# A change to a kernel

A Trainium2 kernel in raw Bass. Each change is traced through the code before it is run; then its result is given, and at the end why.

## The inputs

From the reference program:

~~~python
D_MODEL = 1024
BATCH = 1
SEQ = 512
DEPTH = 1
HEAD_DIM = 64
N_HEADS = 8
N_KV_HEADS = 2
GROUP = N_HEADS // N_KV_HEADS
WINDOW = 128
BLOCK = 128
ATTN_SCALE = HEAD_DIM ** -0.5
ATTN_WIDTH = N_HEADS * HEAD_DIM
KV_WIDTH = N_KV_HEADS * HEAD_DIM
CONV_GROUPS = 8
CONV_WIDTH = CONV_GROUPS * 64
CONV_K = 3
IN_WIDTH = ATTN_WIDTH + 2 * KV_WIDTH + 3 * CONV_WIDTH + 2 * D_MODEL
D_FF = 2816
FFN_CONV_K = 3
NORM_EPS = 1e-5
DEPTH_2 = 2
CHUNK = 64
MIX_WIDTH = D_MODEL
ATT_HEADS = 8
ATT_HEAD_DIM = 64
ATT_WIDTH = ATT_HEADS * ATT_HEAD_DIM
LEFT_CHUNKS = 8
BAND = (LEFT_CHUNKS + 1) * CHUNK
REL_CLIP = 256
RET_HEADS = 4
RET_HEAD_DIM = 128
RET_WIDTH = RET_HEADS * RET_HEAD_DIM
SPLIT_WIDTHS = (ATT_WIDTH, ATT_WIDTH, ATT_WIDTH, ATT_WIDTH,
                RET_WIDTH, RET_WIDTH, RET_WIDTH, RET_WIDTH)
IN_WIDTH_2 = sum(SPLIT_WIDTHS)
EPS = 1e-6
ROPE_BASE = 10000.0
NEG_INF = -1e30
_drawn_inputs = setup_inputs
def setup_inputs(seed=0):
    out = dict(first_inputs(seed))
    for name, value in second_inputs(seed + 1).items():
        if name != "x":
            out[name + "_2"] = value
    return out
def setup_inputs(seed=0):
    import zlib
    import numpy as np
    out = dict(_drawn_inputs(seed))
    spreads = {}
    factors = {'sinks': 7.599, 'ffn_norm': 2.922, 'rel_bias_2': 8.0, 'final_gain_2': 2.867}
    for name, (base, spread) in spreads.items():
        noise = np.random.default_rng([zlib.crc32(name.encode()), seed]).standard_normal(out[name].shape)
        drawn = base * np.exp(spread * noise) if base else spread * noise
        out[name] = __import__('jax').numpy.asarray(drawn.astype(out[name].dtype))
    for name, factor in factors.items():
        out[name] = (out[name] * factor).astype(out[name].dtype)
    return out
~~~

## The kernel

This version passes the check below. Parts that the changes do not touch are left out, as marked.

~~~python
import numpy as np
import concourse.bass as bass
from concourse import mybir
from contextlib import ExitStack
def block_then_hybrid_layers(
    nc, x, mix_norm, w_in, b_in, sinks, conv_w, w_attn_branch, w_conv_branch, w_out, ffn_norm, w_up,
    ffn_conv_w, w_down, final_norm, positions_2, norm_gain_2, w_in_2, w_out_2, rel_rev, final_gain_2,
    const_a, const_d, out,
):
    F32 = mybir.dt.float32
    F32R = mybir.dt.float32r
    I32 = mybir.dt.int32
    ALU = mybir.AluOpType
    ACT = mybir.ActivationFunctionType
    class Counter:
        def __init__(self, sem):
            self.sem, self.n = sem, 0
    class Line(Counter):
        def __init__(self, sem):
            super().__init__(sem)
            self.items, self.past = [], {}
        def put(self, ins, after, done, step):
            need = {}
            for tok in flat(after):
                src, val = tok
                if val > self.past.get(src, 0):
                    need[src] = max(val, need.get(src, 0))
            self.past.update(need)
            if done is not None:
                done.n += step
            self.items.append(([(s.sem, v) for s, v in need.items()], ins, done, step))
            return (done, done.n) if done is not None else None
        def play(self, e):
            for waits, ins, done, step in self.items:
                for sem, val in waits:
                    e.wait_ge(sem, val)
                i = ins(e)
                if done is not None:
                    i.then_inc(done.sem, step)
    def flat(toks):
        if toks is None:
            return
        if isinstance(toks, tuple) and len(toks) == 2 and isinstance(toks[0], Counter):
            yield toks
            return
        for t in toks:
            yield from flat(t)
    ctx = ExitStack()
    with ctx:
        sem = lambda n: ctx.enter_context(nc.semaphore(n))
        PE, DV, AC, PO, SP = (Line(sem("s_" + n)) for n in ("pe", "dve", "act", "pool", "sp"))
        top = [(nc.sbuf_base + 31) // 32 * 32]
        limit = nc.sbuf_usable_end // 32 * 32
        def at(name, floats, off, dt=F32):
            assert off + 4 * floats <= limit, (name, off + 4 * floats, limit)
            return nc.alloc_sbuf_tensor_at(name, [128, floats], dt, offset=off)
        def sb(name, floats, dt=F32):
            off = top[0]
            top[0] += (4 * floats + 31) // 32 * 32
            return at(name, floats, off, dt)
        NRAW, NW = 3, 4
        RAW = sb("raw", NRAW * 1024)
        WHI = sb("whi", NW * 1024, F32R)
        WLO = sb("wlo", NW * 1024, F32R)
        H = sb("h", 4096)
        x0_off = top[0]
        X0H, X0L = sb("x0h", 4096, F32R), sb("x0l", 4096, F32R)
        x1_off = top[0]
        X1H, X1L = sb("x1h", 4096, F32R), sb("x1l", 4096, F32R)
        XTM = at("xtm", 4096, x1_off)
        RB = sb("rb", 512)
        CA = sb("ca", 200)
        ones_off = top[0]
        ONESR = sb("ones", 128, F32R)
        FOLD = at("fold", 128, ones_off)
        COLS = sb("cols", 288)
        STAT = sb("stat", 272)
        SMX = sb("smx", 64)
        ROT = sb("rot", 1024)
        DEC = sb("dec", 2048)
        TMP = sb("tmp", 3072)
        pool_off = top[0]
        def pool_plan(prefix, plan):
            off, got = pool_off, []
            for name, floats, dt in plan:
                got.append(at(prefix + name, floats, off, dt))
                off += (4 * floats + 31) // 32 * 32
            return got
        XMH, XML, PA, PTA, ZC, ROWS, RX, MASK, PDA, PXA = pool_plan("a_", [
            ("xmh", 4096, F32R), ("xml", 4096, F32R), ("p", 1024, F32), ("pt", 2048, F32R),
            ("zc", 514 * 2 + 512 * 2, F32), ("rows", 384, F32),
            ("rx", 512, F32), ("mask", 256, F32), ("pd", 1024, F32), ("px", 2048, F32)])
        _, UB, CB = pool_plan("f_", [("sums", 2048, F32), ("u", 4 * 514, F32), ("c", 4 * 512, F32)])
        SETS, PB, PTB, S2, MB, PD, PX = pool_plan("b_", [
            ("sets", 8192, F32R), ("p", 2560, F32), ("pt", 2560, F32R),
            ("s2", 1024, F32), ("m", 512, F32), ("pd", 1280, F32), ("px", 1280, F32)])
        MB2 = at("mb2", 512, x1_off + 4 * (4096 + 4 * 512))
        SUMS = at("sums", 1024, pool_off)
        SQ = at("sq", 1024, pool_off + 4 * 1024)
        NRM = at("nrm", 96, pool_off + 4 * 4096)
        RB2 = at("rb2", 512, x1_off + 4 * (4096 + 5 * 512))
        RC = at("rc", 512, x1_off + 4 * (4096 + 6 * 512))
        RS = at("rs", 512, x1_off + 4 * (4096 + 7 * 512))
        GAIN = at("gain", 1024, x0_off)
        OUTB = at("outb", 4096, x0_off + 4 * 4096)
        DIAG = at("diag", 1024, pool_off + 4 * 4608, F32R)
        YB = at("yb", 512, pool_off - 4 * 512)
        PS = [ctx.enter_context(nc.psum_tensor(f"ps{i}", [128, 512], F32)) for i in range(8)]
        bank_free = {i: [] for i in range(8)}
        def claim(bank):
            free, bank_free[bank] = bank_free[bank], None
            assert free is not None, bank
            return free
        ONES = ONESR[:, :].bitcast(F32)
        IDENT = CA[:, 0:128]
        MASKN = MASK[:, :]
        INVF = CA[:, 128:129]
        SGN = CA[:, 129:130]
        TWOPI = CA[:, 130:131]
        AHEAD = CA[:, 131:195]
        TURN = [part * 2.0 ** (-12 * i - 12) for i, part in enumerate((0x28B, 0xE60, 0xDB9, 0x391, 0x054))]
        def f32(ap):
            return ap.bitcast(F32)
        def act(o, i, func=ACT.Copy, scale=1.0, bias=None, accum=None, after=()):
            kw = {"scale": scale}
            if bias is not None:
                kw["bias"] = bias
            if accum is not None:
                kw["accum_out"] = accum
            return AC.put(lambda e: e.activation(o, i, func, **kw), after, AC, 1)
        def tt(o, a, b, op, after=(), on=DV):
            return on.put(lambda e: e.tensor_tensor(o, a, b, op), after, on, 1)
        def stt(o, a, s, b, op0, op1, after=()):
            return DV.put(lambda e: e.scalar_tensor_tensor(o, a, s, b, op0, op1), after, DV, 1)
        def ts(o, a, s1, s2, op0, op1=None, after=(), on=DV):
            if op1 is None:
                return on.put(lambda e: e.tensor_scalar(o, a, s1, None, op0), after, on, 1)
            return on.put(lambda e: e.tensor_scalar(o, a, s1, s2, op0, op1), after, on, 1)
        def copy(o, a, after=(), on=DV):
            return on.put(lambda e: e.tensor_copy(o, a), after, on, 1)
        def ttr(o, a, b, op0, op1, init, accum, after=()):
            return DV.put(lambda e: e.tensor_tensor_reduce(o, a, b, 1.0, init, op0, op1, accum), after, DV, 1)
        def blocks(o, i, after=()):
            return DV.put(lambda e: e.transpose(o, i), after, DV, 1)
        def add_up(o, i, after=()):
            return DV.put(lambda e: e.tensor_reduce(o, i, mybir.AxisListType.X, ALU.add), after, DV, 1)
        def memset(o, v, after=(), on=PO):
            return on.put(lambda e: e.memset(o, v), after, on, 1)
        def mm(o, l, r, start, stop, after=(), mark=False):
            return PE.put(lambda e: e.matmul(o, l, r, start=start, stop=stop), after, PE if mark else None, 1)
        def tr(o, i, ident, after=(), mark=False):
            return PE.put(lambda e: e.transpose(o, i, ident), after, PE if mark else None, 1)
        def dma(o, i, done, after=(), on=None):
            return (on or SP).put(lambda e: e.dma_start(o, i), after, done, 16)
        agenda, step_no, n_prod = {}, [0], [0]
        def later(n, work):
            agenda.setdefault(step_no[0] + n, []).append(work)
        def begin(work):
            n = next(work, None)
            if n is not None:
                later(n, work)
        def step():
            step_no[0] += 1
            for work in agenda.pop(step_no[0], []):
                begin(work)
        def hook():
            n_prod[0] += 1
            if n_prod[0] % 8 == 0:
                step()
        def at_once(work):
            for _ in work:
                pass
        def halves_later(hi, lo, src, after, free=()):
            th = act(hi, src, after=[after, free])
            yield 1
            return th, tt(lo, src, f32(hi), ALU.subtract, after=[after, th, free])
        class Slots:
            def __init__(self, aps, ids=None, free=None):
                self.aps, self.i = aps, -1
                self.ids = range(len(aps)) if ids is None else ids
                self.free = [[] for _ in aps] if free is None else free
            def take(self):
                self.i += 1
                k = self.ids[self.i % len(self.ids)]
                free, self.free[k] = self.free[k], None
                assert free is not None
                return k, self.aps[k], free
        def cols(n, used=[0]):
            used[0] += n
            assert used[0] <= 272
            return STAT[:, used[0] - n:used[0]]
        plan = []
        def kview(w):
            return w.rearrange("(k p) c -> p k c", p=128)
        def plan_fm(w, m, k0=0, nk=8, on_pool=False):
            plan.append(([(0, nk, kview(w)[:, k0:k0 + nk, 128 * m:128 * m + 128])], nk, 128, on_pool))
        def plan_tm(w, k0, c0, nk, n):
            plan.append(([(0, nk, kview(w)[:, k0:k0 + nk, c0:c0 + n])], nk, n, False))
        raw_sems = [Counter(sem(f"s_raw{i}")) for i in range(NRAW)]
        class Stream:
            def __init__(self):
                self.n_dma = self.n_split = self.n_take = 0
                self.raw, self.lo_read, self.hi, self.lo, self.done = {}, {}, {}, {}, {}
            def load(self):
                i = self.n_dma
                if i >= len(plan):
                    return
                self.n_dma += 1
                parts, nk, nc_, _ = plan[i]
                base = 1024 * (i % NRAW)
                for k0, k1, src in parts:
                    dst = RAW[:, base + k0 * nc_:base + k1 * nc_].rearrange("p (k c) -> p k c", c=nc_)
                    self.raw[i] = dma(dst, src, raw_sems[i % NRAW], after=self.lo_read.get(i - NRAW, ()))
            def split(self):
# ... lines 215 to 217 left out
                self.n_split += 1
                parts, nk, nc_, on_pool = plan[i]
                n = nk * nc_
                raw = RAW[:, 1024 * (i % NRAW):1024 * (i % NRAW) + n]
                hi = WHI[:, 1024 * (i % NW):1024 * (i % NW) + n]
# ... lines 223 to 225 left out
                yield 1
                self.lo[i] = tt(lo, raw, f32(hi), ALU.subtract, after=[self.raw[i], free, self.hi[i]],
                                on=PO if on_pool else DV)
                self.lo_read[i] = self.lo[i]
                self.load()
            def split_in_two(self, cut):
                i, self.n_split = self.n_split, self.n_split + 1
                b, w = 1024 * (i % NRAW), 1024 * (i % NW)
                spans = [(0, cut), (cut, 1024)]
                th = [act(WHI[:, w + a:w + e], RAW[:, b + a:b + e], after=self.raw[i]) for a, e in spans]
                tl = [tt(WLO[:, w + a:w + e], RAW[:, b + a:b + e], f32(WHI[:, w + a:w + e]), ALU.subtract,
                         after=[self.raw[i], t]) for (a, e), t in zip(spans, th)]
                self.lo_read[i] = tl[1]
                self.load()
                return th, tl
            def take(self):
                i = self.n_take
                self.n_take += 1
                nk, nc_ = plan[i][1:3]
                b = 1024 * (i % NW)
                v = lambda t: t[:, b:b + nk * nc_].rearrange("p (k c) -> p k c", c=nc_)
                return i, v(WHI), v(WLO)
        W = Stream()
# ... lines 249 to 266 left out
            def __init__(self, hi, lo):
                self.hi = hi[:, :].rearrange("p (k c) -> p k c", c=512)
                self.lo = lo[:, :].rearrange("p (k c) -> p k c", c=512)
                self.th, self.tl = {}, {}
            def ks(self, a, b, w0=0):
                return [(w0 + k - a, self, k) for k in range(a, b)]
# ... lines 273 to 275 left out
        T = Slots([TMP[:, 512 * i:512 * i + 512] for i in range(5)])
        def tiles(a):
            return a.rearrange("p (t c) -> p t c", c=128)
        def rsqrt_of(src, n, scale, eps, after, on=DV, c=None, read=None):
            c = cols(3 * n) if c is None else c
            v, y, a = c[:, 0:n], c[:, n:2 * n], c[:, 2 * n:3 * n]
# ... lines 282 to 298 left out
        def make_diag(r, after):
            c = cols(8)
            rh, rl = c[:, 0:4], c[:, 4:8]
            t = copy(rh.bitcast(F32R), r, after=after)
            t = tt(rl, r, rh, ALU.subtract, after=t)
            for i, part in enumerate((rh, rl)):
                d = tiles(DIAG[:, 512 * i:512 * i + 512])
                t = tt(d, IDENT.unsqueeze(1).broadcast_to([128, 4, 128]), part.unsqueeze(2).broadcast_to([128, 4, 128]),
                       ALU.mult, after=[t, diag_free])
            return t
        def spread_rows(dst, tdiag, bank, free=()):
            mm(PS[bank][:, :], ONESR[:, :], DIAG[:, 0:512], True, False, after=[tdiag, t_ones, claim(bank)])
            tp = mm(PS[bank][:, :], ONESR[:, :], DIAG[:, 512:1024], False, True, mark=True)
            diag_free[:] = [tp]
            ta = act(dst, PS[bank][:, :], after=[tp, free])
            bank_free[bank] = [ta]
            return ta
        def token_sums(n, bank):
            turned = blocks(SQ[:, 0:512 * n], SUMS[:, 0:512 * n], after=[sums_tok[i] for i in range(n)])
            part = SUMS[:, 0:16 * n]
            t = add_up(part, SQ[:, 0:512 * n].rearrange("p (j b) -> p j b", b=32), after=turned)
            yield
            o = PS[bank][:, 0:16 * n]
            yield o, mm(o, FOLD[:, :], part, True, True, after=[t, va["fold"], claim(bank)], mark=True)
        def spread(dst, r, after):
            return blocks(dst.rearrange("p (j b) -> p j b", b=32), r.unsqueeze(2).broadcast_to([128, 16, 32]), after)
        def by_token(r, after):
            o = cols(4)
            for i in range(4):
                t = act(o[32 * i:32 * i + 32, :], r[32 * i:32 * i + 32, i::4], after=after)
            return o, t
# ... lines 330 to 359 left out
        PARTS = [(0, 6), (6, 14), (14, 22)]
# ... lines 361 to 407 left out
        for _ in range(NRAW - 3):
            W.load()
        act(COLS[:, 280:281], ONES[:, 0:1], after=t_ones)
        MIX = lambda k: COLS[:, k:k + 1]
        BCOL = lambda m: COLS[:, 8 + m:9 + m]
        FFN = lambda k: COLS[:, 42 + k:43 + k]
        FIN = lambda k: COLS[:, 50 + k:51 + k]
        NG2 = lambda k: COLS[:, 66 + k:67 + k]
        CONV = lambda k, j: COLS[:, 74 + 4 * k + j:75 + 4 * k + j]
        QB = lambda j: COLS[:, 218 + j:219 + j]
        HB = lambda j: COLS[:, 222 + j:223 + j]
        FG = lambda k: COLS[:, 238 + k:239 + k]
        SINK, NSINK = COLS[:, 264:272], COLS[:, 272:280]
        def FCONV(k, f):
            i = 44 * k + f
            i = 90 + i if i < 128 else 86 + i - 128
            return COLS[:, i:i + 1]
        def busy(n):
            for _ in range(n):
                mm(PS[7][:, 0:128], ONES[:, :], ONES[:, :], True, True, after=t_ones)
        busy(9)
        tv = tr(PS[0][:, 0:8], rows[0][0:8, :], IDENT[0:8, 0:8], after=[t_mix, t_id], mark=True)
        t_mix = copy(COLS[:, 0:8], PS[0][:, 0:8], after=tv)
        bank_free[0] = [t_mix]
        def vectors_to_columns():
            free = claim(7)
            for i, n, c0 in ((1, 82, 8), (2, 128, 90)):
                tv = tr(PS[7][:, c0:c0 + n], rows[i][0:n, :], IDENT[0:n, 0:n], after=[t_rows, t_id, free], mark=True)
            t = copy(COLS[:, 8:218], PS[7][:, 8:218], after=tv)
            bank_free[7] = [t]
            t = ts(COLS[:, 218:222], COLS[:, 8:12], -0.125, None, ALU.mult, after=t)
            ts(COLS[:, 222:238], COLS[:, 26:42], 0.5, None, ALU.mult)
            tt(COLS[:, 238:246], COLS[:, 50:58], COLS[:, 58:66], ALU.mult)
            return ts(NSINK, SINK, -1.0, None, ALU.mult, after=t_snk)
# ... lines 442 to 452 left out
            def low():
                X0.tl[k] = stt(lo, PS[bank][:, :], MIX(k), f32(hi), ALU.mult, ALU.subtract, after=[tp, X0.th[k]])
# ... lines 455 to 460 left out
            def rest():
                h_tok[k] = act(Hk(k), PS[bank][:, :], after=[X0.tl[k]])
                bank_free[bank] = [X0.tl[k], h_tok[k]]
# ... lines 464 to 489 left out
        for t in range(4):
# ... lines 491 to 493 left out
            else:
                t_sq.append(act(o, o, ACT.Square, accum=s, after=[t_xtr]))
        t_xdead = [t_xtr, t_sq]
        rb = {}
        class Banks:
            def __init__(self, ids):
                self.ids, self.i = ids, -1
            def next(self):
                self.i += 1
                return self.ids[self.i % len(self.ids)]
        def scaled(bank, tok):
            k, t, free = T.take()
            a = tt(t, PS[bank][:, :], RB[:, :], ALU.mult, after=[tok, rb["rb"], free])
            bank_free[bank] = [a]
            return k, t, a
        def proj(evac):
            bank = banks.next()
            tok = product(W.take(), bank, X0.ks(0, 8), True, True, last=True)
            begin(evac(bank, tok))
            begin(W.split())
# ... lines 514 to 526 left out
        def backwards(a):
            return tiles(a)[:, :, ::-1]
        def rows_of(e):
            return slice(64 * e, 64 * e + 64), slice(64 - 64 * e, 128 - 64 * e)
        QS = [X1H[:, 512 * h:512 * h + 512] for h in range(8)]
        KH = [X1L[:, 512 * g:512 * g + 512] for g in range(2)]
        KL = [X1L[:, 1024 + 512 * g:1536 + 512 * g] for g in range(2)]
        VV = X1L[:, 2048:3072].rearrange("p (g b c) -> p g b c", g=2, c=128)
        qk_tok, vv_tok = {}, []
        def double_k(khs, kls, t, bias, after, free):
            toks, own = [], []
            for e in range(2):
                r, o = rows_of(e)
                b = None if bias is None else bias[r, :]
                fn = ACT.Copy if bias is None else ACT.Identity
                own.append(act(khs[e][r, :], t[r, :], fn, bias=b, after=[after, free]))
                toks.append([act(khs[e][o, :], t[r, :], fn, bias=b, after=[after, free])])
            yield 1
            for e in range(2):
                r, o = rows_of(e)
                for dst in (r, o):
                    a = [after, own[e], free]
                    if bias is None:
                        tl = tt(kls[e][dst, :], t[r, :], f32(khs[e][r, :]), ALU.subtract, after=a)
                    else:
                        tl = stt(kls[e][dst, :], t[r, :], bias[r, :], f32(khs[e][r, :]), ALU.add, ALU.subtract, after=a)
                toks[e].append(tl)
            return toks
        def stack_q(qs, t, bias, after, free):
            toks = []
            for e in range(2):
                r, o = rows_of(e)
                fn, b = (ACT.Copy, None) if bias is None else (ACT.Identity, bias[r, :])
                toks.append([act(qs[e][r, :], t[r, :], fn, bias=b, after=[after, free])])
            yield 1
            for e in range(2):
                r, o = rows_of(e)
                a = [after, toks[e], free]
                if bias is None:
                    tl = tt(qs[e][o, :], t[r, :], f32(qs[e][r, :]), ALU.subtract, after=a)
                else:
                    tl = stt(qs[e][o, :], t[r, :], bias[r, :], f32(qs[e][r, :]), ALU.add, ALU.subtract, after=a)
                toks[e].append(tl)
            return toks
        def evac_k(bank, tok):
            k, t, a = scaled(bank, tok)
            yield 1
            qk_tok["k"] = yield from double_k(KH, KL, t, BCOL(4), [a, va["cols"]], t_xdead)
            T.free[k] = qk_tok["k"]
        def evac_v(bank, tok):
            k, t, a = scaled(bank, tok)
            yield 1
            a = act(t, t, ACT.Identity, bias=BCOL(5), after=[a, va["cols"]])
            yield 4
            free = claim(5)
            for b in range(4):
                tp = tr(PS[5][:, 128 * b:128 * b + 128], t[:, 128 * b:128 * b + 128], IDENT,
                        after=[a, free], mark=b == 3)
            T.free[k] = [tp]
            yield 1
            src = PS[5][:, :].rearrange("p (b g d) -> p g b d", b=4, g=2)
            for g in range(2):
                th = act(VV[:, g, :, 0:64], src[:, g, :, :], after=[tp, t_xdead])
            yield 1
            for g in range(2):
                tl = tt(VV[:, g, :, 64:128], src[:, g, :, :], f32(VV[:, g, :, 0:64]), ALU.subtract, after=[tp, th])
            vv_tok.extend([th, tl])
            bank_free[5] = [th, tl]
        def evac_q(j):
            def go(bank, tok):
                k, t, free = T.take()
                a = stt(t, PS[bank][:, :], -0.125, RB[:, :], ALU.mult, ALU.mult, after=[tok, rb["rb"], free])
                bank_free[bank] = [a]
                yield 1
                toks = yield from stack_q(QS[2 * j:2 * j + 2], t, QB(j), [a, va["cols"]], t_xdead)
                qk_tok[2 * j], qk_tok[2 * j + 1] = toks
                T.free[k] = toks
            return go
        pa, pta = Slots([PA[:, :]]), Slots([PTA[:, 0:1024], X1L[:, 3072:4096]])
        pt_lo = Slots([PTA[:, 1024:2048]])
        smx = Slots([SMX[:, 32 * i:32 * i + 32] for i in range(2)])
        att_done = []
        pxa = Slots([PXA[:, 0:1024], PXA[:, 1024:2048]])
        pda_free, spot_a_free = [[]], [[], []]
        SPOT_A = [nc.dram_tensor(f"turned_a{i}", (128, 1024), F32).ap() for i in range(2)]
        def unit_a(g, n):
            c0 = 128 if n == 0 else 0
            kts = [1] if n == 0 else [0, 1]
            outs, ends, free = [], [], {3: claim(3), 4: claim(4)}
            for i in range(4):
                h, bank = 4 * g + i, 3 + i // 2
                o = PS[bank][:, 256 * (i % 2) + c0:256 * (i % 2) + 256]
                q = QS[h][:, 128 * n:128 * n + 128]
                keys = slice(128 * (n - 1) + c0, 128 * (n + 1))
                mm(o, q, KH[g][:, keys], True, False, after=[qk_tok[h], qk_tok["k"][g], free[bank]])
                tp = mm(o, q, KL[g][:, keys], False, True, mark=i % 2 == 1)
                outs.append(o)
                ends += [tp, tp] if i % 2 else []
            yield 1
            ks, s, sfree = smx.take()
            mn, nm, rs, es, den, rd = (s[:, 4 * i:4 * i + 4] for i in range(6))
            _, p_all, pfree = pa.take()
            ps = [p_all[:, 256 * i + c0:256 * i + 256] for i in range(4)]
            for i, o in enumerate(outs):
# ... lines 631 to 636 left out
            for i in range(4):
                t_e = act(ps[i], ps[i], ACT.Exp, scale=-1.0, bias=nm[:, i:i + 1], accum=rs[:, i:i + 1], after=t_nm)
            t_es = act(es, es, ACT.Exp, after=t_d)
            yield 1
            t_den = tt(den, rs, es, ALU.add, after=[t_e, t_es])
            t_rd = DV.put(lambda e: e.reciprocal(rd, den), t_den, DV, 1)
            t_p = [act(ps[i], ps[i], scale=rd[:, i:i + 1], after=t_rd) for i in range(4)]
            smx.free[ks] = t_p
            yield 1
            nk = len(kts)
            pd = PDA[:, 0:512 * nk].rearrange("p (d k i c) -> p k i d c", d=4, k=nk, i=4)
            for j, kt in enumerate(kts):
                tb = blocks(pd[:, j], p_all.rearrange("p (i k d c) -> p k i d c", i=4, k=2, d=4)[:, kt], after=[t_p, pda_free[0]])
            pa.free[0] = [tb]
            u = (2 * n + g) % 2
            spot = SPOT_A[u][:, 0:512 * nk]
            t_out = dma(spot, PDA[:, 0:512 * nk], d_po, after=[tb, spot_a_free[u]])
            pda_free[0] = [t_out]
            yield 2
            kx, px, xfree = pxa.take()
            px = px[:, 0:512 * nk]
            back = spot.rearrange("(j p) (d x) -> d p j x", j=4, d=4)
            for d in range(4):
                t_px = dma(px[32 * d:32 * d + 32, :].rearrange("p (j x) -> p j x", j=4), back[d], d_px[kx],
                           after=[t_out, xfree])
            spot_a_free[u] = [t_px]
            yield 4
            kh, hi, hi_free = pta.take()
            hi = hi[:, 0:512 * nk]
            th = act(hi, px, after=[t_px, hi_free, t_xdead])
            yield 1
            _, lo, lo_free = pt_lo.take()
            lo = lo[:, 0:512 * nk]
            tl = tt(lo, px, f32(hi), ALU.subtract, after=[t_px, th, lo_free])
            pxa.free[kx] = [th, tl]
            yield 3
            o, free = PS[6 + u], claim(6 + u)
            by_q = lambda a, j: a.rearrange("p (q x) -> p q x", q=4)[:, :, 128 * j:128 * j + 128]
            for j, kt in enumerate(kts):
                v = VV[:, g, n - 1 + kt, :]
                mm(o[:, :], v, by_q(hi, j), j == 0, False, after=[vv_tok, th, free])
                tp = mm(o[:, :], v, by_q(lo, j), False, j == nk - 1, after=tl, mark=j == nk - 1)
            pta.free[kh] = pt_lo.free[0] = [tp]
            yield 1
            k, t, free = T.take()
            top_, bot = (o[r, :].rearrange("p (q j e c) -> p e j q c", q=4, e=2, c=32) for r in
                         (slice(0, 64), slice(64, 128)))
            other = t[:, 0:256].rearrange("p (j q c) -> p j q c", j=2, q=4)
            full_ = t[:, 256:512].rearrange("p (j q c) -> p j q c", j=2, q=4)
            full = t[:, 256:512].rearrange("p (j c) -> p j c", c=128)
            c1 = act(other[0:64], bot[:, 0], after=[tp, free])
            c2 = act(other[64:128], top_[:, 1], after=[tp, free])
            yield 1
            a1 = tt(full_[0:64], top_[:, 0], other[0:64], ALU.add, after=[c1, c2])
            a2 = tt(full_[64:128], bot[:, 1], other[64:128], ALU.add, after=[c2])
            bank_free[6 + u] = [a1, a2]
            yield 1
            blk = slice(128 * n, 128 * n + 128)
            toks = yield from halves_later(XM.hi[:, 2 * g:2 * g + 2, blk], XM.lo[:, 2 * g:2 * g + 2, blk], full, [a1, a2])
            T.free[k] = list(toks)
            for j in (2 * g, 2 * g + 1):
                XM.th.setdefault(j, []).append(toks[0])
                XM.tl.setdefault(j, []).append(toks[1])
            att_done.append(tp)
        zs = Slots([ZC[:, 514 * i:514 * i + 514] for i in range(2)])
        ccs = Slots([ZC[:, 1028 + 512 * i:1540 + 512 * i] for i in range(2)])
        t_pad = [memset(z[:, 0:2], 0.0) for z in zs.aps]
        conv = {}
        def conv_taps(c, z, w, after, free):
            t1 = act(c, z[:, 2:514], scale=w[2], after=[after, free])
            yield 1
            t2 = stt(c, z[:, 1:513], w[1], c, ALU.mult, ALU.add, after=[after, t1])
            return [t1, stt(c, z[:, 0:512], w[0], c, ALU.mult, ALU.add, after=t2)]
        def evac_cx(j):
            def go(bank, tok):
                k, t, a = scaled(bank, tok)
                yield 1
                kz, z, free = zs.take()
                conv["z"] = kz, z, act(z[:, 2:514], t, ACT.Identity, bias=BCOL(14 + j), after=[a, free])
                T.free[k] = [conv["z"][2]]
            return go
        def evac_cc(j):
            def go(bank, tok):
                k, t, a = scaled(bank, tok)
                kz, z, tz = conv["z"]
                tz = stt(z[:, 2:514], t, BCOL(10 + j), z[:, 2:514], ALU.add, ALU.mult, after=[a, tz])
                T.free[k] = [tz]
                yield 1
                kc, c, free = ccs.take()
                toks = yield from conv_taps(c, z, [CONV(i, j) for i in range(3)], [tz, t_pad], free)
                conv["c"] = kc, c, toks
                zs.free[kz] = toks
            return go
        def evac_cb(j):
            def go(bank, tok):
                k, t, a = scaled(bank, tok)
                kc, c, tc = conv["c"]
                a = stt(t, t, BCOL(6 + j), c, ALU.add, ALU.mult, after=[a, tc])
                ccs.free[kc] = [a]
                yield 1
                XM.th[4 + j], XM.tl[4 + j] = yield from halves_later(XM.hi[:, 4 + j, :], XM.lo[:, 4 + j, :], t, a)
                T.free[k] = [XM.th[4 + j], XM.tl[4 + j]]
            return go
        va = {}
        def norm_a():
            va["cols"] = vectors_to_columns()
            r, t = rsqrt_of(ss, 4, 1.0 / 1024, 1e-5, t_sq)
            va["diag"] = make_diag(r, t)
            for rest in rests.values():
                rest()
            begin(W.split())
        def spread_a():
            rb["rb"] = spread_rows(RB[:, :], va["diag"], 7)
# ... lines 750 to 761 left out
        def rotary_turns():
            R_ = [DEC[:, 0:512], DEC[:, 512:1024], DEC[:, 1024:1536], ROT[:, 512:1024],
                  DEC[:, 1536:2048], TMP[:, 2560:3072], RX[:, :], ROT[:, 0:512]]
            p = lambda o, a, s1, s2, op0, op1=None, after=(): ts(o, a, s1, s2, op0, op1, after=after, on=PO)
            b = lambda o, a, c, op, after=(): tt(o, a, c, op, after=after, on=PO)
            t_pos = dma(R_[0].bitcast(I32), bass.AP(tensor=positions_2.tensor, offset=positions_2.offset,
                                                     ap=[[0, 128], [1, 512]]), d_pos)
            t = copy(R_[1], R_[0].bitcast(I32), after=t_pos, on=PO)
            t = p(R_[0], R_[1], INVF, None, ALU.mult, after=[t, t_c])
            t = p(R_[1], R_[0], 4097.0, None, ALU.mult, after=t)
            t = b(R_[2], R_[1], R_[0], ALU.subtract, after=t)
            t = b(R_[1], R_[1], R_[2], ALU.subtract, after=t)
            t = b(R_[2], R_[0], R_[1], ALU.subtract, after=t)
            t = memset(R_[3], 0.0, after=t)
            magic = 12582912.0
            def whole(dst, tok):
                tok = p(R_[6], dst, magic, -magic, ALU.add, ALU.add, after=tok)
                return b(dst, dst, R_[6], ALU.subtract, after=tok)
            for a, n in ((R_[1], 5), (R_[2], 4)):
                for i in range(n):
                    t = p(R_[4], a, TURN[i], None, ALU.mult, after=t)
                    t = copy(R_[5].bitcast(I32), R_[4], after=t, on=PO)
                    t = copy(R_[6], R_[5].bitcast(I32), after=t, on=PO)
                    t = b(R_[4], R_[4], R_[6], ALU.subtract, after=t)
                    t = b(R_[3], R_[3], R_[4], ALU.add, after=t)
                    t = whole(R_[3], t)
            t = p(R_[7], R_[3], 0.25, None, ALU.add, after=t)
            rot["turns"] = whole(R_[7], t)
        def rotary_sines():
            c = act(ROT[:, 0:512], ROT[:, 0:512], ACT.Sin, scale=TWOPI, after=[rot["turns"], t_c])
            rot["tok"] = [c, act(ROT[:, 512:1024], ROT[:, 512:1024], ACT.Sin, scale=SGN, after=rot["turns"])]
        t = tt(FOLD[:, 0:32], IDENT[:, 0:32], IDENT[:, 32:64], ALU.add, after=rb["rb"])
        for i in (64, 96):
            t = tt(FOLD[:, 0:32], FOLD[:, 0:32], IDENT[:, i:i + 32], ALU.add, after=t)
        va["fold"] = [copy(FOLD[:, i:i + 32], FOLD[:, 0:32], after=t) for i in (32, 64, 96)]
        rotary_turns()
        ths = Slots([ZC[:, 512 * i:512 * i + 512] for i in range(4)])
        for f in ths.free:
            f.extend([conv["c"][2], ccs.free[1]])
        gates = []
        def evac_gate(j):
            def go(bank, tok):
                k, t, a = scaled(bank, tok)
                yield 1
                kk, th, free = ths.take()
                gates.append((kk, th, act(th, t, ACT.Tanh, scale=0.5, bias=HB(j), after=[a, free, ccs.free])))
                T.free[k] = [gates[-1][2]]
            return go
# ... lines 810 to 822 left out
        def merge_tile(m):
            ba, bc = banks.next(), banks.next()
            w = W.take()
            tok_a = product(w, ba, XM.ks(0, 4), True, True)
            tok_c = product(w, bc, XM.ks(4, 8, 4), True, True, last=True)
            begin(merge(m, ba, bc, tok_a, tok_c))
            begin(W.split())
# ... lines 830 to 839 left out
        h_read = {}
        def add_square(i, m, scale, after):
            s = SUMS[:, 512 * i:512 * i + 512]
            q = SQ[:, 512 * i:512 * i + 512]
            if m == 0:
                sums_tok[i] = act(s, Hk(m), ACT.Square, scale=scale, after=after)
                return sums_tok[i]
            tq = act(q, Hk(m), ACT.Square, scale=scale, after=[after, sq_free[i]])
            sums_tok[i] = tt(s, s, q, ALU.add, after=[tq, sums_tok[i]], on=PO)
            sq_free[i] = [sums_tok[i]]
            return tq
        def new_h(m, bank, tok, gain, scales):
# ... lines 852 to 864 left out
            h_read[m].append(X0.tl[m])
        def out_tiles(nk, late, gain, scales, group):
            ws = [W.take() for _ in range(group)]
            bs = [banks.next() for _ in range(group)]
# ... lines 869 to 882 left out
            def go():
                sums = token_sums(n, 7)
                next(sums)
                yield wait
                o, tok = next(sums)
                r, t = rsqrt_of(o, 16 * n, 1.0 / 1024, eps, tok, c=NRM[:, 0:48 * n])
                bank_free[7] = [t]
                rb["rb"] = spread(RB[:, :], r[:, 16 * n - 16:16 * n], [t, rb["rb"]])
                if eps != 1e-5 or n == 2:
                    st["r"] = by_token(r[:, 16 * n - 16:16 * n], t)
                if n == 2:
                    rb["rb2"] = spread(RB2[:, :], r[:, 0:16], t)
# ... lines 895 to 951 left out
        PO_T = [0, 128, 384, 768]
        PT_K = [0, 512, 1024, 896]
        AT_K = [0, 4, 7, 9]
        turn_free, h_back_tok = [[], []], []
        HT = nc.dram_tensor("h_turned", (1024, 512), F32).ap()
        pd_free, spot_free = [[]], [[], []]
        SPOT = [nc.dram_tensor(f"turned_{i}", (128, 1280), F32).ap() for i in range(2)]
        def layer_b(l):
# ... lines 960 to 965 left out
            def load_bias(i):
                k, o, free = ms.take()
                src = bass.AP(tensor=rel_rev.tensor, offset=rel_rev.offset + (8 * l + i) * 640, ap=[[1, 128], [1, 512]])
                t = dma(o, src, d_m[k], after=free)
                a = ts(o[:, 0:448], o[:, 0:448], -1.0, None, ALU.mult, after=t, on=PO)
                bias_of[i] = k, o, [a, tt(o[:, 448:512], AHEAD, o[:, 448:512], ALU.subtract, after=[t, t_c], on=PO)]
# ... lines 972 to 975 left out
            def views(s):
                z = sets[s % 2]
                f = lambda a, n: z[:, a:a + n]
                if s < 4:
                    return {"kh": [f(0, 512), f(512, 512)], "kl": [f(1024, 512), f(1536, 512)],
                            "q": [f(2048, 512), f(2560, 512)]}
                return {"kh": f(0, 512), "kl": f(512, 512), "qh": f(1024, 512), "ql": f(1536, 512)}
            def v_at(j, t):
                if j == 3:
                    z = SETS[:, 0:6144].rearrange("p (s c) -> p s c", c=3072)
                    return z[:, :, 2048 + 256 * t:2304 + 256 * t]
                z = X1H[:, 2048:4096] if j == 1 else SETS[:, 6144:8192]
                return z[:, 512 * t:512 * t + 512].rearrange("p (s c) -> p s c", c=256)
            def ev_k(s):
                def go(bank, tok):
                    k, t, a = scaled(bank, tok)
                    yield 1
                    v = views(s)
                    tok_k[s] = yield from double_k(v["kh"], v["kl"], t, None, a, qk_free[s % 2])
                    T.free[k] = tok_k[s]
                return go
            def ev_q(s):
                def go(bank, tok):
                    k, t, free = T.take()
                    a = stt(backwards(t), tiles(PS[bank][:, :]), -0.125, tiles(RB[:, :]), ALU.mult, ALU.mult,
                            after=[tok, rb["rb"], free])
                    bank_free[bank] = [a]
                    yield 1
                    tok_q[s] = yield from stack_q(views(s)["q"], t, None, a, qk_free[s % 2])
                    T.free[k] = tok_q[s]
                return go
# ... lines 1007 to 1042 left out
            def ev_g(s):
                def go(bank, tok):
                    k, t, a = scaled(bank, tok)
                    yield 1
                    k2, th, f2 = T.take()
                    t1 = act(th, t, ACT.Tanh, scale=0.5, after=[a, f2])
                    yield 1
                    k3, s2, f3 = s2s.take()
                    t2 = stt(s2, th, 1.0, t, ALU.add, ALU.mult, after=[a, t1, f3])
                    tok_s2[s] = k3, s2, t2
                    T.free[k], T.free[k2] = [t2], [t2]
                return go
# ... lines 1055 to 1075 left out
                def score(t, o, free):
                    qs = v["q"][e][:, 128 * t:128 * t + 128]
                    n = 128 * (t + 1)
                    mm(o, qs, v["kh"][e][:, 0:n], True, False, after=[tok_k[s][e], tok_q[s][e], free])
                    return mm(o, qs, v["kl"][e][:, 0:n], False, True, mark=True)
# ... lines 1081 to 1094 left out
                def biased(t, tp):
                    return ttr(p[t], outs[t], bias[:, 512 - 128 * (t + 1):512], ALU.add, ALU.min, 3e38, mn[:, t:t + 1],
                               after=[tp, t_bias, pfree, sfree])
                def soft(t, tok):
                    return act(p[t], p[t], ACT.Exp, scale=-1.0, bias=mn[:, t:t + 1], accum=rs[:, t:t + 1], after=tok)
# ... lines 1100 to 1175 left out
            def keep_rb2():
                t = act(MB[:, :], RB2[:, :], after=[rb["rb2"], ms.free[0]])
                slot_free[5].append(t)
                rb2c.append(t)
                yield
            def h_final(k):
                h_tok[k] = stt(Hk(k), Hk(k), FIN(k), MB[:, :], ALU.mult, ALU.mult, after=[rb2c, h_read[k]])
                ms.free[0] = [h_tok[k]]
                yield
            def a_step_later(work):
                yield 1
                yield from work
            y_half, rk_tok, rq_tok = {}, {}, {}
            def ret(i):
                s = 4 + i
                v = views(s)
                def score(kt, bank, c0, free):
                    n = 512 - 128 * kt
                    o = PS[bank][:, c0:c0 + n]
                    kk, q = slice(128 * kt, 128 * kt + 128), slice(128 * kt, 512)
                    mm(o, v["kh"][:, kk], v["qh"][:, q], True, False, after=[rk_tok[s], rq_tok[s], free])
                    mm(o, v["kh"][:, kk], v["ql"][:, q], False, False)
                    return o, mm(o, v["kl"][:, kk], v["qh"][:, q], False, True, mark=True)
                def decay(kt, o, tp):
                    a0, n = PT_K[kt], 512 - 128 * kt
                    return tt(pb[:, a0:a0 + n], o, DEC[:, 512 * i:512 * i + n], ALU.mult, after=[tp, rot["dec"], pfree])
# ... lines 1202 to 1251 left out
                yield 1
                rr, t4, t_read = rsqrt_of(PS[bank][:, 0:16], 16, 1.0 / 128, 1e-6, tp, on=DV if i == 3 else PO, c=c, read=DV)
                bank_free[bank] = [t_read]
                if i < 3:
                    yield 5 if i == 2 else 4
                t5 = spread(sq, rr, t4)
                t6 = tt(out, out, sq, ALU.mult, after=[t5, t1])
                yield 1
                while s not in tok_s2:
# ... lines 1261 to 1273 left out
            def h_turn(k):
                pd = PD[:, 512 * (k % 2):512 * (k % 2) + 512]
                t = blocks(pd.rearrange("p (i t c) -> p i t c", i=4, t=4),
                           Hk(k).rearrange("p (t i c) -> p i t c", t=4, i=4), after=[h_tok[k], pd_free[0], turn_free[k % 2]])
                turn_free[k % 2] = [dma(HT[128 * k:128 * k + 128, :], pd, d_ht[k % 2], after=t)]
                h_read[k].append(t)
                yield
            def h_back(i):
                src = HT.rearrange("(x j) (i c) -> i j x c", x=32, i=4)[i]
                h_back_tok.append(dma(H[32 * i:32 * i + 32, :].rearrange("p (x c) -> p x c", c=128), src, d_hb,
                                      after=[turn_free, [h_read[k] for k in range(8)]]))
                yield
# ... lines 1286 to 1294 left out
            for s in range(4, 8):
                evs += [ev_r(s, "kh", "kl", rk_tok), ev_r(s, "qh", "ql", rq_tok)]
                evs += [[2], [], [], [ev_g(4), ev_g(5), ev_g(6), ev_g(7)]][s - 4]
            for i, n in enumerate((68, 76, 84, 90)):
# ... lines 1299 to 1311 left out
            for n, ev in enumerate(evs[2:]):
                if n == 1:
                    banks = Banks([0, 1, 2])
                    a1 = tt(RC[:, :], ROT[:, 0:512], RB[:, :], ALU.mult, after=[rb["rb"], rot["tok"]], on=PO)
                    rc_tok[0] = [a1, tt(RS[:, :], ROT[:, 512:1024], RB[:, :], ALU.mult, after=[rb["rb"]], on=PO)]
                if isinstance(ev, int):
                    project_v(ev)
# ... lines 1319 to 1332 left out
        def out_half(t, bank, tok):
            o = ob[:, t, 0:512]
            a = stt(small(o), small(PS[bank][:, :]), 0.5, hv[:, 0:16, t, :], ALU.mult, ALU.add, after=[tok, h_back_tok])
            kq, q, fq = T.take()
            b = act(q, o, ACT.Square, accum=so[:, t:t + 1], after=[a, fq])
            T.free[kq] = [b]
            bank_free[bank] = [a]
            o_tok[t] = b
        def out_mm(bank, t, k, kk, w, start, stop, mark, a=0, b=512):
            i, wh, wl = w
            xh, xl = X1.hi[:, k, 128 * t:128 * t + 128], X1.lo[:, k, 128 * t:128 * t + 128]
            mm(PS[bank][:, 0:b - a], xh, wh[:, kk, a:b], start, False, after=[W.hi[i], X1.th[k], claim(bank) if start else ()])
            hook()
            mm(PS[bank][:, 0:b - a], xh, wl[:, kk, a:b], False, False, after=[W.lo[i]])
            hook()
            tok = mm(PS[bank][:, 0:b - a], xl, wh[:, kk, a:b], False, stop, after=[X1.tl[k]], mark=mark)
            hook()
            return tok
# ... lines 1351 to 1362 left out
        def out_part(t, a, b, bank):
            c0, n = 512, b - a
            for k in range(8):
                tok = out_mm(bank, t, k, k % 2, ws[k // 2], k == 0, k == 7, k == 7, a - c0, b - c0)
            o = ob[:, t, a:b]
            x_ = stt(small(o), small(PS[bank][:, 0:n]), 0.5, hv[:, a // 32:b // 32, t, :], ALU.mult, ALU.add, after=tok)
            bank_free[bank] = [x_]
            sq = cols(1)
            kq, q, fq = T.take()
            y = ttr(q[:, 0:n], o, o, ALU.mult, ALU.add, 0.0, sq, after=[x_, fq])
            T.free[kq] = [y]
            return sq, y
        o = ob[:, 3, 0:512]
        tg = [tt(o, o, GAIN[:, 0:512], ALU.mult, after=[o_tok[3], t_gain], on=PO)]
        for t in range(4):
            parts = [(512, 1024)] if t < 3 else [(512, 768), (768, 1024)]
            sm = cols(1)
            tsm = ts(sm, so[:, t:t + 1], 1.0 / 1024, 1e-6, ALU.mult, ALU.add, after=o_tok[t])
            for i, (a, b) in enumerate(parts):
                sq, y = out_part(t, a, b, (3 + t + i) % 8)
                if b < 1024:
                    s2 = cols(1)
                    tsm = stt(s2, sq, 1.0 / 1024, sm, ALU.mult, ALU.add, after=[tsm, y])
                    sm = s2
                    o = ob[:, t, a:b]
                    tg.append(tt(o, o, GAIN[:, a:b], ALU.mult, after=[y, t_gain]))
            c = cols(3)
            v, r, a = c[:, 0:1], c[:, 1:2], c[:, 2:3]
            tr_ = act(r, sq, ACT.Sqrt, scale=1.0 / 1024, bias=sm, after=[tsm, y])
            tv = stt(v, sq, 1.0 / 1024, sm, ALU.mult, ALU.add, after=[tsm, y])
            tr_ = DV.put(lambda e, r=r: e.reciprocal(r, r), tr_, DV, 1)
            tr_ = tt(a, r, r, ALU.mult, after=tr_)
            tr_ = stt(a, a, -0.5, v, ALU.mult, ALU.mult, after=[tr_, tv])
            tr_ = stt(r, a, 1.5, r, ALU.add, ALU.mult, after=tr_)
            if t < 3:
                for a in (0, 512):
                    o = ob[:, t, a:a + 512]
                    tf = stt(o, o, r, GAIN[:, a:a + 512], ALU.mult, ALU.mult, after=[tr_, t_gain])
                t_done = dma(out[0][128 * t:128 * t + 128, :], ob[:, t, :], d_out, after=tf)
            else:
                tf = act(ob[:, t, 0:512], ob[:, t, 0:512], scale=r, after=[tr_, tg])
                t_done = dma(out[0][128 * t:128 * t + 128, 0:512], ob[:, t, 0:512], d_out, after=tf, on=AC)
                o = ob[:, t, 512:768]
                tf = ts(o, o, r, None, ALU.mult, after=[tr_, tg])
                o = ob[:, t, 768:1024]
                tf = stt(o, o, r, GAIN[:, 768:1024], ALU.mult, ALU.mult, after=[tr_, t_gain])
                t_done = dma(out[0][128 * t:128 * t + 128, 512:1024], ob[:, t, 512:1024], d_out, after=tf)
        assert W.n_take == len(plan) and not agenda
        with nc.Block() as block:
            @block.sync
            def _(e):
                SP.play(e)
                e.wait_ge(t_done[0].sem, t_done[1])
            @block.scalar
            def _(e):
                AC.play(e)
            @block.vector
            def _(e):
                DV.play(e)
            @block.gpsimd
            def _(e):
                PO.play(e)
            @block.tensor
            def _(e):
                PE.play(e)
_INS = ["x", "mix_norm", "w_in", "b_in", "sinks", "conv_w", "w_attn_branch", "w_conv_branch", "w_out", "ffn_norm",
        "w_up", "ffn_conv_w", "w_down", "final_norm", "positions_2", "norm_gain_2", "w_in_2", "w_out_2",
        "rel_bias_2", "final_gain_2"]
def _constants():
# ... lines 1432 to 1437 left out
    a[:, 384] = np.tile(freq, 2)
# ... lines 1439 to 1445 left out
def kernel(**inputs):
# ... lines 1447 to 1450 left out
    def give(name, a):
        arrays[f"in_{name}_dram"] = a
        args.append(nc.dram_tensor(f"in_{name}_dram", a.shape, mybir.dt.from_np(a.dtype), kind="ExternalInput").ap())
# ... lines 1454 to 1462 left out
    args.append(nc.dram_tensor("out_0_dram", (1, 512, 1024), mybir.dt.float32, kind="ExternalOutput").ap())
# ... lines 1464 to 1467 left out
~~~

## The check

Each version is built for the chip and then run in the instruction-level simulator with its race detector on. The run must end, and the outputs must be finite and agree with the reference within bounds. A version can fail by a data race, a semaphore race, a deadlock, NaN or inf, wrong values, a read of memory that it has not written, or a refusal by the build. The simulator fills memory that was never written with NaN and refuses most reads of bytes that still belong to an earlier tile.

## Change 1, to the kernel above

~~~diff
--- before.py
+++ after.py
@@ -1388,9 +1388,8 @@
                     tg.append(tt(o, o, GAIN[:, a:b], ALU.mult, after=[y, t_gain]))
             c = cols(3)
             v, r, a = c[:, 0:1], c[:, 1:2], c[:, 2:3]
-            tr_ = act(r, sq, ACT.Sqrt, scale=1.0 / 1024, bias=sm, after=[tsm, y])
             tv = stt(v, sq, 1.0 / 1024, sm, ALU.mult, ALU.add, after=[tsm, y])
-            tr_ = DV.put(lambda e, r=r: e.reciprocal(r, r), tr_, DV, 1)
+            tr_ = ts(r, v, -0.5, None, ALU.pow, after=tv, on=PO)
             tr_ = tt(a, r, r, ALU.mult, after=tr_)
             tr_ = stt(a, a, -0.5, v, ALU.mult, ALU.mult, after=[tr_, tv])
             tr_ = stt(r, a, 1.5, r, ALU.add, ALU.mult, after=tr_)
~~~

### Trace

1. The diff is one hunk in the output loop, run for t = 0..3. It removes the ACT `Sqrt` that wrote `r` from `sq` and `sm`. It removes the DVE `reciprocal(r, r)`. It adds a Pool `tensor_scalar` that writes `r` from `v` with immediate -0.5 and `ALU.pow`, after `tv`. All operands are `[128, 1]` slices of STAT. The semaphores are DV, PO and AC; no DMA semaphore or PSUM bank changes.

2. Who writes `v` before Pool reads it? `tv = stt(v, sq, 1.0 / 1024, sm, ALU.mult, ALU.add, after=[tsm, y])` writes all of `c[:, 0:1]` on DVE. The Pool item carries `after=tv`, so `put` emits a wait on DV's value unless `PO.past` already covers it. `tv` is a new, higher DV count each trip, and the increment sits on the `stt` itself. The read is ordered.

3. Who reads `r` next? `tt(a, r, r, ALU.mult, after=tr_)` has `tr_ = (PO, n)`, and DVE waits for it. `put` raises `done.n` by 1 for this Pool item and `play` attaches `then_inc` with the same step, so counts agree. The next two `stt` calls wait on DV tokens in turn; the last rewrites `r` in place after Pool's write has been awaited. `cols(3)` hands out fresh columns, so no older reader of `r` exists, and the budget of 272 is unchanged.

4. Is the arithmetic still right? Before, `r` was 1/sqrt(sq/1024 + sm). Now `r` is v^-0.5 with v = sq/1024 + sm, the same value. Then a = r*r, a = -0.5*a*v, r = (a + 1.5)*r, one Newton step about the same root. For t = 3, `sm` is already `s2`, which includes the first part's sum, and `v` uses it too. `sm` includes 1e-6 and the sums are of squares, so v is positive and the power finite.

5. Is the operation legal on Pool? `ts(..., None, ALU.pow, on=PO)` takes the `op1 is None` branch, the same call form as `p(R_[1], R_[0], 4097.0, None, ALU.mult)` on Pool. Operands are fp32 in SBUF, so the ban on Pool touching PSUM is not met. The Trainium skill does not say which ALU operations Pool accepts. The body of `rsqrt_of`, called with `on=PO`, is left out and cannot settle `pow`. This remains an uncertainty, not a demonstrated refusal.

6. Did removing the ACT step drop an order that other accesses used? The old chain made DVE wait on ACT before the final multiply. For t = 0, `tf` overwrites `ob[:, 0, 0:512]`, which ACT's `Square` in `out_half` reads. That read is `o_tok[0]`, and `tsm = ts(sm, so[:, t:t + 1], ..., after=o_tok[t])` still makes DVE wait for it before `tv`, Pool and `tf`. The same line covers t = 1 and 2 and also `so`. Columns 512:1024 are written and squared by DVE, and `y` is awaited on the path through `tv`.

7. On t = 3, Pool multiplies `ob[:, 3, 0:512]` by GAIN after `o_tok[3]`; ACT scales the result `after=[tr_, tg]`, and `tg[0]` is that Pool token. `ob[:, 3, 512:768]` is scaled on DVE with `tg` as well. The part 768:1024 waits for `tr_` and `t_gain`. The `past` tables are rebuilt as the program is generated, so an ACT wait formerly covered by the `Sqrt` wait is now emitted where needed.

8. Can DVE and Pool wait in a circle? Pool's queue holds the `tg[0]` multiply first, waiting on `o_tok[3]` and `t_gain`. `o_tok[3]` was produced before the loop and depends on work placed ahead of it. Then pow for t = 0 waits on DVE's `tv`, earlier in DVE's queue than the `tt` that waits on Pool. Trips 1, 2 and 3 repeat this with increasing counts. Each wait points to an item generated earlier, so no cycle forms. Pool/DVE port contention blocks only while an instruction runs.

9. Does a Pool core mix-up matter? The pow reads and writes the same partitions per core, and `v` comes from DVE. The semaphore fires only when all eight cores complete, before DVE reads `r`.

10. No fault follows from the printed lines. The riskiest access is Pool's read of `v` and the return of `r`, closed by `after=tv` and `tt(a, r, r, ALU.mult, after=tr_)`. The remaining doubt is Pool's acceptance of `pow`. The forecast is a pass.

Verdict before the run: it passes the check (chance of passing: 90 in 100).

### Result

The version was refused by the build.

~~~text
AssertionError: tensor_scalar on nc.gpsimd: op0=pow and op1=bypass must each be one of bypass, add, subtract, mult, max, min, is_equal, is_gt, is_ge, is_le, is_lt, the Pool engine's TENSOR_SCALAR op set (neuron-cc: NCC_IXCG966 "Instruction engine check failed (Pool)"; a bit-vector op pair is a Vector-engine-only form there, NCC_IBIR766). not_equal and the bit-vector ops run on nc.vector.tensor_scalar; divide, pow, mod and abs_max on neither engine's tensor_scalar
  line 1421, in block_then_hybrid_layers: @block.gpsimd
  line 1423, in _: PO.play(e)
  line 37, in play: i = ins(e)
  line 137, in <lambda>: return on.put(lambda e: e.tensor_scalar(o, a, s1, None, op0), after, on, 1)
~~~

## Trying a fix

The message refuses op0=pow in a Pool `tensor_scalar`; op1=bypass is in its list. The frame at line 1423 plays Pool's queue, and line 137 is the `op1 is None` branch of `ts`. The item is the added `ts(r, v, -0.5, None, ALU.pow, after=tv, on=PO)`, the only printed use of `pow`. Step 5 raised this doubt and left it open. Moving the line to DVE would not help, since the message rules out `pow` on either engine's `tensor_scalar`. The repair tried here supplies an inverse root without `Sqrt`, `reciprocal` or `pow`. On Pool, the bits of `v` can be read as an integer, halved, and subtracted from 1597463007 with `mult` and `add`. That seed is up to about 3.5% off, so the single Newton step must become three.

~~~diff
--- before.py
+++ after.py
@@ -1390,8 +1390,11 @@
             v, r, a = c[:, 0:1], c[:, 1:2], c[:, 2:3]
             tv = stt(v, sq, 1.0 / 1024, sm, ALU.mult, ALU.add, after=[tsm, y])
-            tr_ = ts(r, v, -0.5, None, ALU.pow, after=tv, on=PO)
-            tr_ = tt(a, r, r, ALU.mult, after=tr_)
-            tr_ = stt(a, a, -0.5, v, ALU.mult, ALU.mult, after=[tr_, tv])
-            tr_ = stt(r, a, 1.5, r, ALU.add, ALU.mult, after=tr_)
+            tr_ = copy(a, v.bitcast(I32), after=tv, on=PO)
+            tr_ = ts(a, a, -0.5, 1597463007.0, ALU.mult, ALU.add, after=tr_, on=PO)
+            tr_ = copy(r.bitcast(I32), a, after=tr_, on=PO)
+            for _ in range(3):
+                tr_ = tt(a, r, r, ALU.mult, after=tr_)
+                tr_ = stt(a, a, -0.5, v, ALU.mult, ALU.mult, after=[tr_, tv])
+                tr_ = stt(r, a, 1.5, r, ALU.add, ALU.mult, after=tr_)
             if t < 3:
                 for a in (0, 512):
~~~

Pool now gets only `mult`, `add` and converting copies, forms that `rotary_turns` already plays there. `a` serves as scratch, so `cols(3)` and the 272-column total stand. Every write and read in the chain waits on the token before it. Rounding the integer to fp32 moves the seed only slightly, and three Newton steps take 3.5% to about 2e-3, 5e-6, then fp32 rounding. The remaining risk is the integer view of one STAT column or an order that the refusal hid. Chance of passing: 92 in 100.

The patched version passed the check.

The run confirms that the copies, the `mult`/`add` pair and the integer views build on Pool, and that the outputs agree within the bounds; the patched version was not run on a chip. The patch cures the fault for the check and keeps `Sqrt` and `reciprocal` out. The message does not require that: it refuses only `pow`, and leaving the other two out keeps what the change set out to do. It gives up the single power: three Pool items and three Newton steps replace one of each. That three steps are needed was not tested.

## Why change 1 failed

The rule comes from the message: each engine's `tensor_scalar` accepts its own set of ALU operations. Nothing is checked while `ts` queues its lambda; the builder judges the operation only when `play` calls `ins(e)`, so no wait or order could help. Before the change, ACT's `Sqrt` and DVE's `reciprocal` formed this estimate, and the printed Pool `tensor_scalar` calls used only `mult` and `add`.

On a chip. The build refuses this version, so no program exists and nothing reaches a chip.

The trace in hindsight. Step 5 went wrong in its weighing. It rightly singled out `ts(..., None, ALU.pow, on=PO)`, but supported it by the call form of `p(R_[1], R_[0], 4097.0, None, ALU.mult)`, which shows that `mult` is accepted and says nothing of `pow`. The printed code gave a signal: every printed Pool `tensor_scalar` uses `ALU.mult` or `ALU.add`, and the inverse square root that the change replaces took `ACT.Sqrt` plus `reciprocal` instead of one power. That is a hint, not proof; the builder's op set decides.

Step 10 repeated the doubt and still forecast a pass. Step 8 speaks of the Pool `tg[0]` multiply as first in Pool's queue; it is ahead of the four new items, but after much earlier Pool work such as `rotary_turns`. The conclusion of no cycle is unaffected. The dataflow and arithmetic of steps 2 to 4 never came into play for the refused version; the patched version keeps the `after=tv` wait and the same root.

To carry over. When a change gives an engine's `tensor_scalar` an ALU operation that no printed call uses there, check the operation against that engine's accepted set before tracing order; here `pow` is refused on Pool and, by the message, on the Vector engine too.
